# A change to a kernel

A Trainium2 kernel in Tile. Each change is traced through the code before it is run; then its result is given, and at the end why.

## The inputs

From the reference program:

~~~python
D_MODEL = 1024
BATCH = 1
SEQ = 1024
DEPTH = 1
CONV_CH = D_MODEL
CONV_WIDTH = 31
N_HEADS = 16
HEAD_DIM = 64
ATTN_DIM = N_HEADS * HEAD_DIM
DILATION_GROUPS = ((128, 1), (512, 4), (2048, 16))
ATTN_BLOCK = 128
D_FF = 2816
FFN_CONV_WIDTH = 3
EPS = 1e-6
SPLITS = (2 * CONV_CH, 2 * CONV_CH + ATTN_DIM, 2 * CONV_CH + 2 * ATTN_DIM, 2 * CONV_CH + 3 * ATTN_DIM)
IN_COLS = 2 * CONV_CH + 3 * ATTN_DIM + 2 * D_MODEL
kernel_name = "hybrid_conformer_conv_dilated_attn_block"
_drawn_inputs = setup_inputs
def setup_inputs(seed: int = 0) -> dict:
    key = jax.random.key(seed)
    ks = jax.random.split(key, 18)
    f32 = jnp.float32
    def nrm(k, shape, scale):
        return jax.random.normal(k, shape, f32) * scale
    return {
        'x': nrm(ks[0], (BATCH, SEQ, D_MODEL), 1.0),
        'norm1_g': 1.0 + nrm(ks[1], (DEPTH, D_MODEL), 0.1),
        'w_in': nrm(ks[2], (DEPTH, D_MODEL, IN_COLS), D_MODEL ** -0.5),
        'gate_b': nrm(ks[3], (DEPTH, 2 * D_MODEL), 0.02),
        'conv_w': nrm(ks[4], (DEPTH, CONV_WIDTH, CONV_CH), CONV_WIDTH ** -0.5),
        'conv_b': nrm(ks[5], (DEPTH, CONV_CH), 0.02),
        'conv_norm_g': 1.0 + nrm(ks[6], (DEPTH, CONV_CH), 0.1),
        'w_conv_out': nrm(ks[7], (DEPTH, CONV_CH, D_MODEL), CONV_CH ** -0.5),
        'q_norm_g': 1.0 + nrm(ks[8], (DEPTH, HEAD_DIM), 0.1),
        'k_norm_g': 1.0 + nrm(ks[9], (DEPTH, HEAD_DIM), 0.1),
        'w_attn_out': nrm(ks[10], (DEPTH, ATTN_DIM, D_MODEL), ATTN_DIM ** -0.5),
        'w_out': nrm(ks[11], (DEPTH, D_MODEL, D_MODEL), D_MODEL ** -0.5),
        'norm2_g': 1.0 + nrm(ks[12], (DEPTH, D_MODEL), 0.1),
        'w_up': nrm(ks[13], (DEPTH, D_MODEL, 2 * D_FF), D_MODEL ** -0.5),
        'ffn_conv_w': nrm(ks[14], (DEPTH, FFN_CONV_WIDTH, 2 * D_FF), FFN_CONV_WIDTH ** -0.5),
        'ffn_conv_b': nrm(ks[15], (DEPTH, 2 * D_FF), 0.02),
        'w_down': nrm(ks[16], (DEPTH, D_FF, D_MODEL), D_FF ** -0.5),
    }
def setup_inputs(seed=0):
    import zlib
    import numpy as np
    out = dict(_drawn_inputs(seed))
    spreads = {}
    factors = {'gate_b': 8.0, 'conv_b': 4.126, 'q_norm_g': 4.121, 'k_norm_g': 3.58, 'ffn_conv_b': 4.043}
    for name, (base, spread) in spreads.items():
        noise = np.random.default_rng([zlib.crc32(name.encode()), seed]).standard_normal(out[name].shape)
        drawn = base * np.exp(spread * noise) if base else spread * noise
        out[name] = __import__('jax').numpy.asarray(drawn.astype(out[name].dtype))
    for name, factor in factors.items():
        out[name] = (out[name] * factor).astype(out[name].dtype)
    return out
~~~

## The kernel

This version passes the check below. Parts that the changes do not touch are left out, as marked.

~~~python
from collections import deque
from contextlib import ExitStack
import numpy as np
import concourse.bass as bass
import concourse.bacc as bacc
import concourse.tile as tile
from concourse import mybir
from concourse.bass_utils import run_bass_kernel_spmd
from concourse.masks import make_identity
from concourse._compat import with_exitstack
F32 = mybir.dt.float32
F32R = mybir.dt.float32r
AF = mybir.ActivationFunctionType
ALU = mybir.AluOpType
AX = mybir.AxisListType
PSUM = bass.MemoryType.PSUM
DRAM = bass.MemoryType.DRAM
P = 128
D = 1024
T = 1024
KT = D // P
H = 16
DH = 64
DFF = 2816
FT = DFF // P
CW = 31
FW = 3
EPS = 1e-6
LAG = 3
FILL = (1.35, 3.05, 1.6, 1.7, 1.45, 2.7, 1.9, 2.0)
BACK = 5
SHARE = 0.6
COVER = (24, 8, 20)
BY_POOL = (3, 6)
EARLY = 2
WARM = 14
C_CW = 0
C_CB = C_CW + KT * CW
C_CG = C_CB + KT
C_GB = C_CG + KT
C_FW = C_GB + 2 * KT
C_FB = C_FW + 2 * FT * FW
C_QG = C_FB + 2 * FT
C_KG = C_QG + 1
C_N = C_KG + 1
@with_exitstack
def block_kernel(ctx: ExitStack, tc: tile.TileContext, x, xT, w_first, g1, g2, pack, mask,
                 w_ch, w_qkv, w_co, w_ao, w_o, w_up, w_down, out):
    nc = tc.nc
    act, dve, pool, pe, sp = nc.scalar, nc.vector, nc.gpsimd, nc.tensor, nc.sync
    cst = ctx.enter_context(tc.tile_pool(name="cst", bufs=1))
    wp = ctx.enter_context(tc.tile_pool(name="wp", bufs=1))
    psB = ctx.enter_context(tc.tile_pool(name="psB", bufs=4, space=PSUM))
    psA_cm = tc.tile_pool(name="psA", bufs=2, space=PSUM, reuse_waits="tile")
    psA = psA_cm.__enter__()
    dr = ctx.enter_context(tc.tile_pool(name="dr", bufs=1, space=DRAM))
    def big_ps(name):
        return psA.tile([P, T], F32, tag="A", name=name)
    def bank_ps(name):
        return psB.tile([P, 512], F32, tag="B", name=name)
    pk = cst.tile([P, C_N], F32, name="pk")
    ident = cst.tile([P, P], F32, name="ident")
    ones = cst.tile([P, P], F32, name="ones")
    mhalf = cst.tile([P, 8], F32, name="mhalf")
    qkg = cst.tile([P, 1], F32, name="qkg")
    def split(hi, lo, src, by=dve):
        act.activation(hi, src, AF.Copy)
        by.tensor_tensor(out=lo, in0=src, in1=hi.bitcast(F32), op=ALU.subtract)
    def stage(src, name):
        raw = wp.tile([P, 1024], F32, tag="raw", bufs=4, name=f"raw_{name}")
        sp.dma_start(raw.rearrange("p (a b) -> p a b", a=src.shape[1]) if len(src.shape) == 3 else raw, src)
        return raw
    def wsplit(src, name, by=dve):
        hi = wp.tile([P, 1024], F32R, tag="whi", bufs=4, name=f"hi_{name}")[:, : src.shape[1]]
        lo = wp.tile([P, 1024], F32R, tag="wlo", bufs=4, name=f"lo_{name}")[:, : src.shape[1]]
        split(hi, lo, src, by)
        return hi, lo
    def wpiece(src, name, raw=None, by=dve):
        raw = stage(src, name) if raw is None else raw
        hi, lo = wsplit(raw, name, by)
        if len(src.shape) == 3:
            hi = hi.rearrange("p (a b) -> p a b", a=src.shape[1])
            lo = lo.rearrange("p (a b) -> p a b", a=src.shape[1])
        return hi, lo
    def rstd_of(dst, ssq, n, tmp):
        dve.tensor_scalar(tmp, ssq, 1.0 / n, EPS, op0=ALU.mult, op1=ALU.add)
        pool.tensor_tensor(out=dst, in0=tmp, in1=mhalf[:, : tmp.shape[1]], op=ALU.pow)
    def rhs(actT, a, half, k):
        return actT(a, half, k) if callable(actT) else actT[a][half][:, k, :]
    def gemm_half(o, w, actT, half):
        hi, lo = w
        for k in range(KT):
            ah, al = rhs(actT, 0, half, k), rhs(actT, 1, half, k)
            pe.matmul(o, hi[:, k, :], ah, start=(k == 0), stop=False)
            pe.matmul(o, hi[:, k, :], al, start=False, stop=False)
            pe.matmul(o, lo[:, k, :], ah, start=False, stop=(k == KT - 1))
            yield
    def product(o, wh, wl, bh, bl, start):
        for k in range(4):
            pe.matmul(o, wh[:, k, :], bh[:, k, :], start=(start and k == 0), stop=False, skip_group_check=not start)
            pe.matmul(o, wh[:, k, :], bl[:, k, :], start=False, stop=False, skip_group_check=not start)
            end = pe.matmul(o, wl[:, k, :], bh[:, k, :], start=False, stop=(k == 3), skip_group_check=not start)
        return end
    def four(t):
        return t.rearrange("p (a b) -> p a b", b=P)
    def gemm_tok(ps, actT, wpieces, tt, low_last=False):
        half, c0 = tt // 4, (tt % 4) * P
        n = 0
        for part in ((0, 2), (1,)) if low_last else ((0, 1, 2),):
            for k in range(KT):
                hi, lo = wpieces[k // 2]
                ah = rhs(actT, 0, half, k)[:, c0 : c0 + P]
                al = rhs(actT, 1, half, k)[:, c0 : c0 + P]
                for i in part:
                    n += 1
                    l, r = ((ah, hi), (ah, lo), (al, hi))[i]
                    pe.matmul(ps, l, r[:, k % 2, :], start=(n == 1), stop=(n == 3 * KT))
    def spill(dst, src):
        sp.dma_start(dst.bitcast(F32), src.bitcast(F32))
    def fetch(dst, src):
        sp.dma_start(dst.bitcast(F32), src.bitcast(F32))
    dq = [[dr.tile([P, 4, T], F32R, name=f"dq{i}_{a}") for a in range(2)] for i in range(2)]
    dk = [[dr.tile([P, 4, T], F32R, name=f"dk{i}_{a}") for a in range(2)] for i in range(2)]
    dv = [dr.tile([P, 8, 8, P], F32R, name=f"dv{i}") for i in range(2)]
    dgate = [dr.tile([P, T], F32, name=f"dgate{i}") for i in range(16)]
    da = dr.tile([P, KT, T], F32, name="da")
    dain = [dr.tile([P, T], F32, name=f"dain{i}") for i in range(KT)]
    db12 = dr.tile([P, 2, 4, 512], F32R, name="db12")
    dya = [dr.tile([P, T], F32, name=f"dya{i}") for i in range(8)]
    do_ = dr.tile([P, KT, T], F32, name="do")
    dff = [dr.tile([P, T], F32, name=f"dff{i}") for i in range(FT)]
    dx2 = [dr.tile([P, D], F32, name=f"dx2_{i}") for i in range(8)]
    dform = [[dr.tile([P, 1024], F32R, name=f"dform{f}_{i}") for i in range(7)] for f in range(3)]
    HALVES = (slice(0, 512), slice(512, 1024))
    pieces = deque()
    count = [0, 0, 0]
    marks = [0, 0]
    def ask_piece(hi, lo, src):
        pieces.append((hi, lo, src, count[2]))
        count[0] += 1
    half_done = []
    def piece_low():
        while half_done:
            hi, lo, src = half_done.pop()
            dve.tensor_tensor(out=lo, in0=src, in1=hi.bitcast(F32), op=ALU.subtract)
            count[1] += 1
    def piece_high(age=0):
        if pieces and count[2] - pieces[0][3] >= age:
            hi, lo, src, _ = pieces.popleft()
            act.activation(hi, src, AF.Copy)
            half_done.append((hi, lo, src))
    def one_piece():
        piece_low()
        piece_high()
        piece_low()
    def side_steps(hT, da):
        aT = []
        uses = []
        def ask_weights(src, name):
            raw = stage(src, name)
            hi = wp.tile([P, 1024], F32R, tag="whi", bufs=4, name=f"hi_{name}")
            lo = wp.tile([P, 1024], F32R, tag="wlo", bufs=4, name=f"lo_{name}")
            for c in HALVES:
                ask_piece(hi[:, c], lo[:, c], raw[:, c])
            return [t.rearrange("p (a b) -> p a b", a=KT) for t in (hi, lo)]
        def ask_conv(half, k):
            raw = stage(da[:, k : k + 2, half * 512 : half * 512 + 512], f"a{half}{k}")
            for i, c in enumerate(HALVES):
                ask_piece(aT[0][half][:, k + i, :], aT[1][half][:, k + i, :], raw[:, c])
            marks[half] = count[0]
        def gate(c, half):
            def go(w):
                gp = bank_ps(f"gate_{c}_{half}")
                if c in turn and half == 1:
                    if not aT:
                        aT.extend(hb_tiles(hb1, "aT"))
                    ask_conv(0, 2 * turn.index(c))
                steps = gemm_half(gp, w, hT, half)
                for _ in range(KT - 1):
                    yield next(steps)
                next(steps)
                sg = cst.tile([P, 512], F32, tag="f2", bufs=2, name=f"gs_{c}_{half}")
                act.activation(sg, gp, AF.Identity, bias=pk[:, C_GB + c : C_GB + c + 1])
                sp.dma_start(dgate[c][:, half * 512 : half * 512 + 512], sg)
                yield
            uses.append((w_ch[16 + c], f"gt{c}", go))
        def conv_out(c, half):
            def go(w):
                if c < 4 and half == 0:
                    ask_conv(1, 2 * c)
                yp = bank_ps(f"ya_{c}_{half}")
                steps = gemm_half(yp, w, aT, half)
                for _ in range(KT - 1):
                    yield next(steps)
                next(steps)
                ya = cst.tile([P, 512], F32, tag="f2", bufs=2, name=f"ya_{c}_{half}")
                act.activation(ya, yp, AF.Copy)
                (sp if c < 4 else act).dma_start(dya[c][:, half * 512 : half * 512 + 512], ya)
                yield
            uses.append((w_co[c], f"co{c}", go))
        turn = range(12, 16)
        for c in range(EARLY, 12):
            for half in range(2):
                gate(c, half)
        for half in range(2):
            for c in turn:
                gate(c, half)
        for c0 in (0, 4):
            for half in range(2):
                for c in range(c0, c0 + 4):
                    conv_out(c, half)
        keys = list(dict.fromkeys(n for _, n, _ in uses))
        src = {n: w for w, n, _ in uses}
        last = {n: i for i, (_, n, _) in enumerate(uses)}
        got = {}
        for i, (_, n, go) in enumerate(uses):
            while len(got) < min(len(keys), keys.index(n) + 3):
                k = len(got)
                if k >= 4 and last[keys[k - 4]] >= i:
                    break
                w = ask_weights(src[keys[k]], keys[k])
                got[keys[k]] = w, count[0]
            w, need = got[n]
            if n.startswith("co"):
                need = max(need, marks[(i - 32 + 2 * EARLY) // 4 % 2])
            while count[1] < need:
                one_piece()
            yield from go(w)
    def load_split(dst, src, half, name, ks=range(0, KT, 2)):
        for k in ks:
            raw = stage(src[:, k : k + 2, half * 512 : half * 512 + 512], f"{name}{half}{k}")
            split(dst[0][half][:, k : k + 2, :], dst[1][half][:, k : k + 2, :],
                  raw.rearrange("p (a b) -> p a b", a=2))
    edge = ctx.enter_context(tc.tile_pool(name="edge", bufs=1, side="right"))
    edge.tile([P, 248], F32, name="edge")
    hb1_cm = tc.tile_pool(name="hb1", bufs=1, side="right", reuse_waits="tile")
    hb1 = hb1_cm.__enter__()
    def hb_tiles(pl, name):
        t = [[pl.tile([P, KT, 512], F32R, tag=f"hb{a}{h}", name=f"{name}{a}{h}") for a in range(2)]
             for h in range(2)]
        return [[t[h][a] for h in range(2)] for a in range(2)]
    pT_cm = tc.tile_pool(name="phT", bufs=1, side="right", reuse_waits="tile")
    pT = pT_cm.__enter__()
    with tc.tile_pool(name="ph0", bufs=1, reuse_waits="tile") as p0:
        tform = lambda n: pT.tile([P, 2, 4, 512], F32R, tag=n, name=f"h{n}")
        g1c = p0.tile([P, KT], F32, name="g1c")
        act.dma_start(g1c, g1)
        xk = [p0.tile([P, 4, T], F32, name=f"xk{i}") for i in range(2)]
        rows = p0.tile([P, T], F32, name="rows")
        st1 = p0.tile([P, 2, 8], F32, name="st1")
        hu = [[pT.tile([P, 4, T], F32R, tag=f"t{2 * a + i + 1}", name=f"hu{a}{i}") for i in range(2)] for a in range(2)]
        raw1 = [wp.tile([P, 4, 256], F32, tag="raw", bufs=4, name=f"raw1_{n}") for n in range(4)]
        for k0, k1 in ((0, 1), (1, 4), (4, 8)):
            act.dma_start(raw1[k0 // 4][:, k0 % 4 : (k1 - 1) % 4 + 1], w_first[0, :, k0:k1])
        for k in range(KT):
            sp.dma_start(xk[k // 4][:, k % 4], xT[k])
        xt = [hb1.tile([P, 4, T], F32, tag=f"hb{i}1", name=f"xt{i}") for i in range(2)]
        for tt in range(8):
            sp.dma_start(xt[tt // 4][:, tt % 4], x[tt * P : (tt + 1) * P, :])
            if tt in (4, 6):
                sp.dma_start(raw1[tt // 2], w_first[1, :, 2 * tt - 8 : 2 * tt - 4])
        sp.dma_start(pk, pack)
        pool.memset(ones, 1.0)
        make_identity(nc, ident)
        pool.memset(mhalf, -0.5)
        h0 = [hb1.tile([P, KT, 512], F32R, tag=f"hb{a}0", name=f"hT{a}0") for a in range(2)]
        upper = [None, None]
        def hT(a, half, k):
            return upper[k // 4][:, a, k % 4, :] if half else h0[a][:, k, :]
        halves = lambda ps: [ps[:, 0:512], ps[:, 512:1024]]
        sub, add, mul = ALU.subtract, ALU.add, ALU.mult
        tt_ = lambda o, a, b, op: dve.tensor_tensor(out=o, in0=a, in1=b, op=op)
        glu = {(0, half): halves(big_ps(f"glugv_0{half}")) for half in range(2)}
        whl = [[wp.tile([P, 4, 256], F32R, tag=t, bufs=4, name=f"{t}1_{n}") for t in ("whi", "wlo")] for n in range(4)]
        def first_high(c, i, ks):
            act.activation(whl[2 * c + i][0][:, ks], raw1[2 * c + i][:, ks], AF.Copy)
        def first_low(c, i, ks):
            tt_(whl[2 * c + i][1][:, ks], raw1[2 * c + i][:, ks], whl[2 * c + i][0][:, ks].bitcast(F32), sub)
        def first_steps(c, half, k, passes, whiches=(0, 1)):
            i, kk = k // 4, k % 4
            for wa, ha in passes:
                for which in whiches:
                    pe.matmul(glu[c, half][which], whl[2 * c + i][wa][:, kk, which * P : which * P + P],
                              hu[ha][i][:, kk, half * 512 : half * 512 + 512],
                              start=(k == 0 and (wa, ha) == (0, 0)), stop=(k == 7 and (wa, ha) == (0, 1)))
        def glu_end(c, half):
            hs = slice(half * 512, half * 512 + 512)
            sg = cst.tile([P, 512], F32, tag="f2", bufs=2, name=f"sg_{c}_{half}")
            tt_(sg, glu[c, half][0], rows[:, hs], mul)
            act.activation(sg, sg, AF.Sigmoid)
            tt_(sg, glu[c, half][1], sg, mul)
            tt_(sg, sg, rows[:, hs], mul)
            sp.dma_start(dain[c][:, hs], sg)
        view = lambda i, half: xk[i][:, :, half * 512 : half * 512 + 512]
        def b_split(i, half):
            if half:
                upper[i] = hb1.tile([P, 2, 4, 512], F32R, tag=f"hb{i}1", name=("b12", "b22")[i])
                hi, lo = upper[i][:, 0], upper[i][:, 1]
            else:
                hi, lo = (h0[a][:, 4 * i : 4 * i + 4] for a in range(2))
            return act.activation(hi, view(i, half), AF.Copy), tt_(lo, view(i, half), hi.bitcast(F32), sub)
        ENG = mybir.EngineType
        HH, HL, LH = ((0, 0),), ((0, 1),), ((1, 0),)
        with tc.manual_schedule(engines={ENG.Activation, ENG.DVE, ENG.PE}):
            warm = bank_ps("warm")
            for i in range(WARM):
                pe.matmul(warm[:, 0:P], ones, ones, start=True, stop=True)
            for k in range(KT):
                i, ks = k // 4, slice(k % 4, k % 4 + 1)
                first_high(0, i, ks)
                act.activation(hu[0][i][:, k % 4], xk[i][:, k % 4], AF.Copy, scale=g1c[:, k : k + 1])
                first_low(0, i, ks)
                dve.scalar_tensor_tensor(out=hu[1][i][:, k % 4], in0=xk[i][:, k % 4], scalar=g1c[:, k : k + 1],
                                         in1=hu[0][i][:, k % 4].bitcast(F32), op0=mul, op1=sub)
                for passes in (HH, LH, HL):
                    for half in range(2):
                        first_steps(0, half, k, passes)
            def square(tt):
                v = xt[tt // 4][:, tt % 4]
                if tt % 2:
                    dve.scalar_tensor_tensor(out=v, in0=v, scalar=1.0, in1=v, op0=mul, op1=mul,
                                             accum_out=st1[:, 0, tt : tt + 1])
                else:
                    act.activation(v, v, AF.Square, accum_out=st1[:, 0, tt : tt + 1])
            for tt in range(6):
                square(tt)
            every = slice(0, 4)
            for i in range(2):
                first_high(1, i, every)
                square(6 + i)
                first_low(1, i, every)
            rstd_of(st1[:, 1], st1[:, 0], D, st1[:, 0])
            early = [wpiece(w_ch[16 + c], f"gt{c}") for c in range(EARLY)]
            glu[1, 0] = [bank_ps(f"glugv_10{which}") for which in range(2)]
            for k in range(KT):
                first_steps(1, 0, k, HH + LH + HL, (0,))
            spread = [bank_ps(f"psr1_{half}") for half in range(2)]
            for tt in range(8):
                pe.transpose(spread[tt // 4][:, tt % 4 * P : tt % 4 * P + P],
                             st1[:, 1, tt : tt + 1].to_broadcast([P, P]), ident)
            for k in range(KT):
                first_steps(1, 0, k, HH + LH + HL, (1,))
            for half in range(2):
                act.activation(rows[:, half * 512 : half * 512 + 512], spread[half], AF.Copy)
            for k in range(KT):
                dve.scalar_tensor_tensor(out=xk[k // 4][:, k % 4], in0=xk[k // 4][:, k % 4], scalar=g1c[:, k : k + 1],
                                         in1=rows, op0=mul, op1=mul)
            b_split(0, 0)
            glu_end(1, 0)
            b_split(1, 0)
            glu[1, 1] = [bank_ps(f"glugv_11{which}") for which in range(2)]
            for which in range(2):
                for k in range(KT):
                    first_steps(1, 1, k, HH + LH + HL, (which,))
            b_split(0, 1)
            ends = b_split(1, 1)
        spill(db12, upper[0])
        def pair_weights(c):
            v = stage(w_ch[c], f"v{c}")
            return v, wsplit(v, f"v{c}", dve if c < 4 else pool)
        def pair_first(xz, w):
            for i, o in enumerate(xz):
                b = [h0[a][:, 4 * i : 4 * i + 4] for a in range(2)]
                product(o, four(w[0])[:, 4 * i : 4 * i + 4], four(w[1])[:, 4 * i : 4 * i + 4], *b, True)
        def pair_sums(c, v):
            g = stage(w_ch[8 + c], f"g{c}")
            s = wp.tile([P, 1024], F32, tag="raw", bufs=4, name=f"s12_{c}")
            a11, a12, a21, a22 = v[:, 0:512], v[:, 512:], g[:, 0:512], g[:, 512:]
            s1, s2 = s[:, 0:512], s[:, 512:]
            by = dve if c == 2 else pool
            add_ = lambda o, a, b, op: by.tensor_tensor(out=o, in0=a, in1=b, op=op)
            add_(s1, a21, a22, ALU.add)
            add_(s2, s1, a11, ALU.subtract)
            sw = wsplit(s, f"s12_{c}", by)
            add_(a21, a11, a21, ALU.subtract)
            gw = wsplit(g, f"s3g_{c}", by)
            add_(a12, a12, s2, ALU.subtract)
            return [four(t) for t in sw], [four(t) for t in gw], [four(t) for t in wsplit(a12, f"s4_{c}", by)]
        def early_gate(c, w, half):
            gp = bank_ps(f"gate_{c}_{half}")
            for _ in gemm_half(gp, w, hT, half):
                pass
            sg = cst.tile([P, 512], F32, tag="f2", bufs=2, name=f"gs_{c}_{half}")
            act.activation(sg, gp, AF.Identity, bias=pk[:, C_GB + c : C_GB + c + 1])
            sp.dma_start(dgate[c][:, half * 512 : half * 512 + 512], sg)
        with tc.issue_after(ends[0].ins), tc.issue_after(ends[1].ins):
            for c in range(EARLY):
                for half in range(2):
                    early_gate(c, early[c], half)
                if c == 0:
                    glu_end(0, 0)
                    glu_end(0, 1)
                    glu_end(1, 1)
            psA_cm.__exit__(None, None, None)
            psC_cm = tc.tile_pool(name="psC", bufs=1, space=PSUM, reuse_waits="tile")
            psC = psC_cm.__enter__()
            psT_cm = tc.tile_pool(name="psT", bufs=2, space=PSUM, reuse_waits="tile")
            psT = psT_cm.__enter__()
            turn_ps = lambda name: psT.tile([P, 512], F32, tag="qt", name=name)
            forms = {}
            def form_high(n, src):
                forms[n] = tform(n)
                act.activation(forms[n][:, 0], src, AF.Copy)
            def form_low(n, src):
                tt_(forms[n][:, 1], src, forms[n][:, 0].bitcast(F32), sub)
            r11, r21, r12, r22 = (view(i, half) for half in range(2) for i in range(2))
            tt_(r22, r22, r12, sub)
            tt_(r12, r12, r11, sub)
            tt_(r11, r22, r11, add)
            form_high("t2", r11)
            form_high("t1", r12)
            form_low("t2", r11)
            form_high("t3", r22)
            form_low("t1", r12)
            tt_(r21, r21, r11, sub)
            form_low("t3", r22)
            form_high("t4", r21)
            form_low("t4", r21)
        v1, w1 = pair_weights(2)
        xz1 = [turn_ps(f"uxz_1{i}") for i in range(2)]
        pair_first(xz1, w1)
        v2, w2 = pair_weights(3)
        xz2 = [bank_ps(f"uxz_2{i}") for i in range(2)]
        pair_first(xz2, w2)
        dve.tensor_tensor(out=qkg, in0=pk[:, C_QG : C_QG + 1], in1=pk[:, C_KG : C_KG + 1], op=ALU.mult)
        dve.tensor_scalar(qkg, qkg, DH ** -0.5, None, op0=ALU.mult)
        uring = hb1.tile([P, 2, 2, T], F32, tag="hb01", name="uring")
        fb = {n: (t[:, 0], t[:, 1]) for n, t in forms.items()}
        fb["b22"] = (upper[1][:, 0], upper[1][:, 1])
        def pair_rest(c, xz, sw, gw, s4):
            uv, ug = uring[:, c % 2, 0], uring[:, c % 2, 1]
            (X, Z), Y = xz, bank_ps(f"uy_{c}")
            p5 = cst.tile([P, 512], F32, tag="f2", bufs=2, name=f"up5_{c}")
            t0, t1 = slice(0, 512), slice(512, 1024)
            (sh, sl), (gh, gl) = sw, gw
            act.activation(uv[:, t0], X, AF.Copy)
            dve.tensor_tensor(out=uv[:, t0], in0=Z, in1=uv[:, t0], op=add)
            product(X, sh[:, 4:8], sl[:, 4:8], *fb["t2"], False)
            act.activation(uv[:, t1], X, AF.Copy)
            product(Y, sh[:, 0:4], sl[:, 0:4], *fb["t1"], True)
            act.activation(p5, Y, AF.Copy)
            product(X, gh[:, 0:4], gl[:, 0:4], *fb["t3"], False)
            dve.tensor_tensor(out=ug[:, t1], in0=X, in1=p5, op=add)
            product(Y, *s4, *fb["b22"], False)
            dve.tensor_tensor(out=uv[:, t1], in0=Y, in1=uv[:, t1], op=add)
            product(X, gh[:, 4:8], gl[:, 4:8], *fb["t4"], False)
            act.activation(ug[:, t0], X, AF.Sigmoid)
            act.activation(ug[:, t1], ug[:, t1], AF.Sigmoid)
            dve.tensor_tensor(out=uv, in0=uv, in1=ug, op=ALU.mult)
            sp.dma_start(dain[c], uv)
        ready = deque([(xz1, *pair_sums(2, v1))])
        for c in range(2, 8):
            pair_rest(c, *ready.popleft())
            if c == 2:
                ready.append((xz2, *pair_sums(3, v2)))
            elif c + 1 < 8:
                v, w = pair_weights(c + 1)
                xz = [(bank_ps if c % 2 == 0 else turn_ps)(f"uxz_{c + 1}{i}") for i in range(2)]
                pair_first(xz, w)
                ready.append((xz, *pair_sums(c + 1, v)))
    pT_cm.__exit__(None, None, None)
    with tc.tile_pool(name="ph1", bufs=1, reuse_waits="tile") as p1, ExitStack() as rest:
        pc = rest.enter_context(tc.tile_pool(name="phc", bufs=1, reuse_waits="tile"))
        p1a_cm = tc.tile_pool(name="ph1a", bufs=1, side="right", reuse_waits="tile")
        p1a = p1a_cm.__enter__()
        t4 = lambda name, dt=F32: p1a.tile([P, 1024], dt, tag="t4", bufs=3, name=name)
        upper[0] = hb1.tile([P, 2, 4, 512], F32R, tag="hb01", name="b12_again")
        fetch(upper[0], db12)
        sqacc = p1.tile([P, T], F32, tag="sqacc", bufs=1, name="sqacc")
        far = p1.tile([P, T], F32, name="prod0")
        apad = []
        for c in range(8):
            a = (p1 if c < 3 else pc).tile([P, CW - 1 + T], F32, name=f"apad_{c}")
            pool.memset(a[:, : CW - 1], 0.0)
            sp.dma_start(a[:, CW - 1 :], dain[c])
            apad.append(a)
        def conv_branch():
            part = pc.tile([P, T], F32, name="part")
            prods = [far, *(pc.tile([P, T], F32, name=f"prod{i}") for i in (1, 2))]
            w = lambda c, j: pk[:, C_CW + c * CW + j : C_CW + c * CW + j + 1]
            bias = lambda c: pk[:, C_CB + c : C_CB + c + 1]
            def by_pool(c):
                a = apad[c]
                act.activation(part, a[:, 0:T], AF.Identity, scale=w(c, 0), bias=bias(c))
                for j in range(1, CW):
                    act.activation(prods[j % 3], a[:, j : j + T], AF.Copy, scale=w(c, j))
                    pool.tensor_tensor(out=a[:, CW - 1 :] if j == CW - 1 else part, in0=prods[j % 3], in1=part,
                                       op=ALU.add)
            def by_dve(c):
                a = apad[c]
                work = psC.tile([P, T], F32, tag="C", name=f"work_{c}")
                dve.tensor_scalar(work, a[:, 0:T], w(c, 0), bias(c), op0=ALU.mult, op1=ALU.add)
                for j in range(1, CW):
                    dve.scalar_tensor_tensor(out=a[:, CW - 1 :] if j == CW - 1 else work, in0=a[:, j : j + T],
                                             scalar=w(c, j), in1=work, op0=ALU.mult, op1=ALU.add)
                return work
            def squares_in(c, sq):
                if c == 0:
                    act.activation(sqacc, apad[c][:, CW - 1 :], AF.Square)
                else:
                    act.activation(sq, apad[c][:, CW - 1 :], AF.Square)
                    dve.tensor_tensor(out=sqacc, in0=sqacc, in1=sq, op=ALU.add)
            for c in range(8):
                if c in BY_POOL:
                    by_pool(c)
                else:
                    squares_in(c, by_dve(c))
            for i, c in enumerate(BY_POOL):
                squares_in(c, prods[i % 2])
            return [a[:, CW - 1 :] for a in apad]
        sqs = [p1a.tile([P, 8, DH + 1], F32, name=f"sq_{i}") for i in range(2)]
        for t in sqs:
            pool.memset(t[:, :, DH:], EPS)
        def qkv_head(ch, tt, ps):
            kind, g8 = ch % 3, ch // 3
            psv = ps.rearrange("p (h d) -> p h d", h=8)
            if kind == 2:
                vt = t4(f"v_{ch}_{tt}", F32R).rearrange("p (h s d) -> p h s d", h=8, s=2)
                split(vt[:, :, 0, :], vt[:, :, 1, :], psv)
                spill(dv[g8][:, :, tt, :], vt.rearrange("p h s d -> p h (s d)"))
                return None
            sq = sqs[tt % 2]
            ss = p1.tile([P, 8], F32, tag="ss8", bufs=4, name=f"ss8_{ch}_{tt}")
            rs = p1.tile([P, 8], F32, tag="rs8", bufs=4, name=f"rs8_{ch}_{tt}")
            act.activation(sq[:, :, :DH], psv, AF.Square, scale=DH ** -0.5)
            dve.tensor_reduce(out=ss, in_=sq, axis=AX.X, op=ALU.add)
            pool.tensor_tensor(out=rs, in0=ss, in1=mhalf, op=ALU.pow)
            qn = p1a.tile([P, 512], F32, tag="qn", bufs=4, name=f"qn_{ch}_{tt}")
            dve.tensor_tensor(out=qn.rearrange("p (h d) -> p h d", h=8), in0=psv,
                              in1=rs.unsqueeze(2).to_broadcast([P, 8, DH]), op=ALU.mult)
            return ch, tt, qn
        def qkv_tail(ch, tt, qn):
            kind, g8 = ch % 3, ch // 3
            pt = turn_ps(f"qt_{ch}_{tt}")
            for j in range(4):
                pe.transpose(pt[:, j * P : (j + 1) * P], qn[:, j * P : (j + 1) * P], ident)
            qh = p1a.tile([P, 512], F32R, tag="qh", bufs=2, name=f"qh_{ch}_{tt}")
            ql = p1a.tile([P, 512], F32R, tag="ql", bufs=2, name=f"ql_{ch}_{tt}")
# ... lines 539 to 548 left out
        for ch in range(6):
            kind, g8 = ch % 3, ch // 3
            wpieces = [wpiece(w_qkv[kind * 2 + g8, :, 2 * j : 2 * j + 2, :], f"qkv{ch}_{j}", by=pool) for j in range(4)]
            for tt in range(8):
                ps = bank_ps(f"qkv_{ch}_{tt}")
# ... lines 554 to 559 left out
        assert all(t is None for t in tails)
        p1a_cm.__exit__(None, None, None)
        p2i_cm = tc.tile_pool(name="ph2i", bufs=1, side="right", reuse_waits="tile")
        p2i = p2i_cm.__enter__()
        def head(h):
            hp, r, g8 = h // 2, (h % 2) * DH, h // 8
            q = p2i.tile([P, T], F32R, tag="q", bufs=2, name=f"q_{h}")
            kh = p2i.tile([P, T], F32R, tag="kh", bufs=2, name=f"kh_{h}")
            kl = p2i.tile([P, T], F32R, tag="kl", bufs=2, name=f"kl_{h}")
            m = p2i.tile([P, T], F32, tag="m", bufs=2, name=f"m_{h}")
            for s in range(2):
                fetch(q[s * DH : (s + 1) * DH, :], dq[g8][s][r : r + DH, hp % 4, :])
                fetch(kh[s * DH : (s + 1) * DH, :], dk[g8][0][r : r + DH, hp % 4, :])
                fetch(kl[s * DH : (s + 1) * DH, :], dk[g8][1][r : r + DH, hp % 4, :])
            sp.dma_start(m, mask[h])
            return q, kh, kl, m
        tiles = {0: head(0)}
        gates = side_steps(hT, da)
        def cover(n):
            for _ in range(n):
                next(gates)
                one_piece()
# ... lines 582 to 586 left out
        rs8 = p1.tile([P, 8], F32, name="crs8")
        cs8 = p1.tile([P, 8], F32, name="css8")
# ... lines 589 to 604 left out
    psA = ctx.enter_context(tc.tile_pool(name="psA2", bufs=2, space=PSUM, reuse_waits="tile"))
    with tc.tile_pool(name="ph2", bufs=1, reuse_waits="tile") as p2:
        vals = {}
        def values(h):
            vals[h] = p2.tile([P, 8, P], F32R, tag="v", bufs=2, name=f"v_{h}")
            fetch(vals[h], dv[h // 8][:, h % 8, :, :])
        def score(h, tiles, i):
# ... lines 612 to 617 left out
            pt = p2.tile([P, nk], F32, tag=f"p{i}", bufs=1, name=f"p_{h}_{i}")
            st = p2.tile([P, 32], F32, tag="st", bufs=4, name=f"st_{h}_{i}")
# ... lines 620 to 623 left out
        def powers(pt, st):
            act.activation(pt, pt, AF.Exp, bias=st[:, 0:1], scale=-1.0, accum_out=st[:, 1:2])
        def share(pt, st):
            dve.reciprocal(st[:, 2:3], st[:, 1:2])
            pool.tensor_scalar(pt, pt, st[:, 2:3], 1.0, op0=ALU.mult, op1=ALU.mult)
        def flip(h, half, pts, kt):
            q0 = max(0, kt - half * 4)
            pp = bank_ps(f"pp_{h}_{half}_{kt}")
            for qb in range(q0, 4):
                pe.transpose(pp[:, qb * P : (qb + 1) * P], pts[qb][:, kt * P : (kt + 1) * P], ident)
            ph = p2.tile([P, 512], F32R, tag="ph", bufs=4, name=f"ph_{h}_{half}_{kt}")
            pl = p2.tile([P, 512], F32R, tag="pl", bufs=4, name=f"pl_{h}_{half}_{kt}")
            c = slice(q0 * P, 512)
            split(ph[:, c], pl[:, c], pp[:, c])
            return kt, ph, pl, c
        outs, opairs = {}, {}
        def weigh(h, half, v, kt, ph, pl, c):
            nkt = half * 4 + 4
            if kt == 0:
                outs[h, half] = bank_ps(f"o_{h}_{half}")
            o = outs[h, half]
            pe.matmul(o[:, c], v[:, kt, :], ph[:, c], start=(kt == 0), stop=False)
            pe.matmul(o[:, c], v[:, kt, :], pl[:, c], start=False, stop=(kt == nkt - 1))
            return (h, half) if kt == nkt - 1 else None
        def result(h, half):
            r = (h % 2) * DH
            if h % 2 == 0 and half == 0:
                opairs[h // 2] = p2.tile([P, T], F32, tag="op", bufs=2, name=f"op_{h}")
            opair, o = opairs[h // 2], outs.pop((h, half))
            cs = slice(half * 512, half * 512 + 512)
            tmp = p2.tile([P, 512], F32, tag="ot", bufs=2, name=f"ot_{h}_{half}")
            act.activation(tmp[r : r + DH, :], o[DH:P, :], AF.Copy)
            dve.tensor_tensor(out=opair[r : r + DH, cs], in0=o[0:DH, :], in1=tmp[r : r + DH, :], op=ALU.add)
            if h % 2 == 1:
                sp.dma_start(do_[:, h // 2, cs], opair[:, cs])
        credit = [0.0]
        def fill(n):
            credit[0] += n
            while credit[0] >= 1.0:
                credit[0] -= 1.0
                next(gates, None)
        slots = [(h, half, n) for h in range(H) for half in range(2) for n in range(4)]
# ... lines 666 to 668 left out
        ENG = mybir.EngineType
        with tc.manual_schedule(engines={ENG.Activation, ENG.DVE, ENG.PE}):
            pend = []
            for at in range(len(slots) + BACK + 1):
                count[2] += 1
                cur = slots[at] if at < len(slots) else None
                rate = FILL[at % 8] if cur else 4
                if cur is not None:
                    h, half, n = cur
# ... lines 678 to 710 left out
    hb2 = ctx.enter_context(tc.tile_pool(name="hb2", bufs=1, reuse_waits="tile"))
    p3_cm = tc.tile_pool(name="ph3", bufs=1, reuse_waits="tile")
    p3 = p3_cm.__enter__()
    if True:
# ... lines 715 to 719 left out
        gb2 = p3.tile([P, D], F32, name="gb2")
        sp.dma_start(gb2, bass.AP(tensor=g2.tensor, offset=g2.offset, ap=[[0, P], [1, D]]))
        def merge(c, w, half, between=None):
            cs = slice(half * 512, half * 512 + 512)
            gg = p3.tile([P, 3, 512], F32, tag="e", bufs=3, name=f"gg_{c}_{half}")
# ... lines 725 to 742 left out
        def wo_piece(j, i, behind=None):
            raw = stage(w_o[j, :, 2 * i : 2 * i + 2, :], f"wo{j}_{i}")
            hi = wp.tile([P, 1024], F32R, tag="whi", bufs=4, name=f"hi_wo{j}_{i}")
            lo = wp.tile([P, 1024], F32R, tag="wlo", bufs=4, name=f"lo_wo{j}_{i}")
            high_ = act.activation(hi, raw, AF.Copy)
            low_ = dve.tensor_tensor(out=lo, in0=raw, in1=hi.bitcast(F32), op=ALU.subtract)
            if behind is not None:
                behind.enter_context(tc.issue_after(high_.ins))
                behind.enter_context(tc.issue_after(low_.ins))
            return [t.rearrange("p (a b) -> p a b", a=2) for t in (hi, lo)]
        wo_first = []
        for c0 in (0, 4):
            ws = [wpiece(w_ao[c], f"ao{c}", ao_raw.pop(0) if ao_raw else None) for c in range(c0, c0 + 4)]
            for half in range(2):
                for c in range(c0, c0 + 4):
# ... lines 758 to 764 left out
        def forms_ahead(f):
            v = stage(w_up[f], f"fv{f}")
            r = hb2.tile([P, 4, 1024], F32R, tag="hb00" if f == 2 else "hb10", name=f"formr{f}")
            if f < 2:
                g = stage(w_up[FT + f], f"fg{f}")
                t = hb2.tile([P, 4, 1024], F32R, tag=f"hb{f}1", name=f"form{f}")
# ... lines 771 to 795 left out
        ss2 = p3.tile([P, 8, 2], F32, name="ss2")
        def transpose_raw(src, tt):
            th, c0 = tt // 4, (tt % 4) * P
            for kh in range(2):
                ps = bank_ps(f"tq_{tt}_{kh}")
                for j in range(4):
                    pe.transpose(ps[:, j * P : (j + 1) * P], src[:, 2 * kh, j * P : (j + 1) * P], ident)
                act.activation(raws[th][:, kh, :, c0 : c0 + P], ps.rearrange("p (a b) -> p a b", a=4), AF.Copy)
        def split_lefts():
            for kh in range(2):
                for q in (slice(0, 2), slice(2, 4)):
                    split(lefts[kh][:, 0, q, :], lefts[kh][:, 1, q, :], raws[0][:, kh, q, :])
        def wo_tile(j, tt, wpieces):
            x2 = p3.tile([P, 3, 512], F32, tag="e", bufs=3, name=f"x2_{j}_{tt}")
            sp.dma_start(x2[:, j], x[tt * P : (tt + 1) * P, j * 512 : j * 512 + 512])
            if j == 1:
                sp.dma_start(x2[:, 0], dx2[tt][:, 0:512])
            ps = bank_ps(f"wo_{j}_{tt}")
            gemm_tok(ps, mT, wpieces, tt)
            return x2, ps
        def wo_add(j, tt, x2, ps):
            dve.tensor_tensor(out=x2[:, j], in0=ps, in1=x2[:, j], op=ALU.add)
            sp.dma_start(dx2[tt][:, j * 512 : j * 512 + 512], x2[:, j])
            act.activation(ps, x2[:, j], AF.Square, accum_out=ss2[:, tt, j : j + 1])
        def wo_rstd(tt):
            s1 = p3.tile([P, 2], F32, tag="s1", bufs=2, name=f"s1_{tt}")
            dve.tensor_tensor(out=s1[:, 0:1], in0=ss2[:, tt, 0:1], in1=ss2[:, tt, 1:2], op=ALU.add)
            rstd_of(s1[:, 1:2], s1[:, 0:1], D, s1[:, 0:1])
            return s1
        def wo_scaled(x2, s1):
            dve.scalar_tensor_tensor(out=x2[:, 0:3:2], in0=x2[:, 0:2], scalar=s1[:, 1:2],
                                     in1=gb2.rearrange("p (a b) -> p a b", a=2), op0=ALU.mult, op1=ALU.mult)
# ... lines 828 to 833 left out
        raws = [hb2.tile([P, 2, 4, 512], F32, tag=f"hb{a}0", name=f"h2raw{a}") for a in range(2)]
        lefts = [hb2.tile([P, 2, 4, 512], F32R, tag=f"hb{a}1", name=f"h2left{a}") for a in range(2)]
# ... lines 836 to 845 left out
        def up_weights(f):
            v = stage(w_up[f], f"uv{f}")
            return v, wsplit(v, f"uv{f}")
        def up_half(o, w, i):
            product(o, four(w[0])[:, 4 * i : 4 * i + 4], four(w[1])[:, 4 * i : 4 * i + 4], *left[i], True)
        def up_first(f, w):
            xz = big_ps(f"xz_{f}")
            for i in range(2):
                up_half(xz[:, i * 512 : i * 512 + 512], w, i)
            return xz
        def up_sums(f, v):
            g = stage(w_up[FT + f], f"ug{f}")
            s = wp.tile([P, 1024], F32, tag="raw", bufs=4, name=f"s12_{f}")
            a11, a12, a21, a22 = v[:, 0:512], v[:, 512:], g[:, 0:512], g[:, 512:]
            s1, s2 = s[:, 0:512], s[:, 512:]
            dve.tensor_tensor(out=s1, in0=a21, in1=a22, op=ALU.add)
            dve.tensor_tensor(out=s2, in0=s1, in1=a11, op=ALU.subtract)
            sw = wsplit(s, f"s12_{f}")
            dve.tensor_tensor(out=a21, in0=a11, in1=a21, op=ALU.subtract)
            gw = wsplit(g, f"s3g_{f}")
            dve.tensor_tensor(out=a12, in0=a12, in1=s2, op=ALU.subtract)
            return [four(t) for t in sw], [four(t) for t in gw], a12
        def fetched(f, i, name):
            hi = wp.tile([P, 1024], F32R, tag="whi", bufs=4, name=f"hi_{name}{f}")
            lo = wp.tile([P, 1024], F32R, tag="wlo", bufs=4, name=f"lo_{name}{f}")
            fetch(hi, dform[f][i])
            fetch(lo, dform[f][i + 1])
            return hi, lo
        def fetched4(f):
            hi = wp.tile([P, 1024], F32R, tag="whi", bufs=4, name=f"hi_s4_{f}")[:, 0:512]
            lo = wp.tile([P, 1024], F32R, tag="wlo", bufs=4, name=f"lo_s4_{f}")[:, 0:512]
            fetch(hi, dform[f][4][:, 0:512])
            fetch(lo, dform[f][4][:, 512:])
            return hi, lo
        cols = (slice(0, 256), slice(256, 512))
        sub, add = ALU.subtract, ALU.add
        def high(n, src, q):
            act.activation(blocks[n][:, 0, :, q], src, AF.Copy)
        def low(n, src, q):
            dve.tensor_tensor(out=blocks[n][:, 1, :, q], in0=src, in1=blocks[n][:, 0, :, q].bitcast(F32), op=sub)
        ENG = mybir.EngineType
        with tc.manual_schedule(engines={ENG.Activation, ENG.DVE, ENG.PE}):
# ... lines 888 to 913 left out
            t1 = [view(wp.tile([P, 1024], F32, tag="raw", bufs=4, name=f"cb_t1_{i}")) for i in range(2)]
            xc = wp.tile([P, 1024], F32, tag="raw", bufs=4, name="xc")
            hb1_cm.__exit__(None, None, None)
            p4r_cm = tc.tile_pool(name="ph4r", bufs=1, side="right", reuse_waits="tile")
            p4r = p4r_cm.__enter__()
            t3 = [view(p4r.tile([P, 1024], F32, tag="st", bufs=2, name=f"cb_t3_{i}")) for i in range(2)]
            blocks = {n: p4r.tile([P, 2, 4, 512], F32R, name=f"blk_{n}") for n in ("t1", "t3", "t2")}
# ... lines 921 to 939 left out
            p4_cm = tc.tile_pool(name="ph4", bufs=1, reuse_waits="tile")
            p4 = p4_cm.__enter__()
            for n in ("b22", "t4"):
                blocks[n] = p4.tile([P, 2, 4, 512], F32R, name=f"blk_{n}")
# ... lines 944 to 963 left out
            X, Z = xz0[:, 0:512], xz0[:, 512:1024]
            Y = bank_ps("y_0")
            product(Y, sh[:, 0:4], sl[:, 0:4], *blk["t1"], True)
            p5 = cst.tile([P, 512], F32, tag="f2", bufs=2, name="p5_0")
# ... lines 968 to 977 left out
            u0 = hb2.tile([P, 4, T], F32, tag="hb00", name="u_0")
# ... lines 979 to 988 left out
    if True:
# ... lines 990 to 1002 left out
        def up_rest(f, xz, sw, gw, s4):
            u = hb2.tile([P, 4, T], F32, tag=f"hb{f % 2}0", name=f"u_{f}")
            uv, ug = u[:, 0], u[:, 1]
            p5 = cst.tile([P, 512], F32, tag="f2", bufs=2, name=f"p5_{f}")
            X, Z = xz if f == 2 else (xz[:, 0:512], xz[:, 512:1024])
            Y = bank_ps(f"y_{f}")
# ... lines 1009 to 1025 left out
        HF, G = FT // 2, 2
        groups = [range(f, min(f + G, HF)) for f in range(0, HF, G)]
        def wload(k, j, fs, pl):
            raw = pl.tile([P, G * 512], F32, tag="raw" if pl is wp else "wr", bufs=4,
                          name=f"wr{k}{j}_{fs[0]}")[:, : len(fs) * 512]
            sp.dma_start(raw.rearrange("p (f d) -> p f d", d=512),
                         w_down[k * HF + fs[0] : k * HF + fs[-1] + 1, :, j * 512 : j * 512 + 512].rearrange("f p d -> p f d"))
            return raw
        early, rooms, rooms0 = [], [], []
        for f in range(FT):
            if f == FT - 1:
                for a, fs in enumerate(groups[:2]):
                    e = hb2.tile([P, 4, 1024], F32R, tag=f"hb{a}1", name=f"early{a}")
# ... lines 1039 to 1042 left out
                    split(e[:, 1], e[:, 2], e[:, 0].bitcast(F32))
                    early.append((e[:, 1], e[:, 2]))
                split(*rooms, wload(0, 0, groups[1], wp))
                split(*rooms0, wload(0, 0, groups[0], wp))
# ... lines 1047 to 1059 left out
    with tc.tile_pool(name="ph5", bufs=1, reuse_waits="tile") as p5_:
        keep3 = {}
        xs_ = [big_ps(f"dx_{n}") for n in range(2)]
        X = [t[:, h * 512 : h * 512 + 512] for t in xs_ for h in range(2)]
        Y = [bank_ps(f"dy_{n}") for n in range(4)]
        def gload(k, half, fs, dst=None):
            raw = dst if dst is not None else p5_.tile([P, G * 512], F32, tag="gr", bufs=4, name=f"gr{k}{half}_{fs[0]}")
            for i, f in enumerate(fs):
                sp.dma_start(raw[:, i * 512 : i * 512 + 512], dff[k * HF + f][:, half * 512 : half * 512 + 512])
            return raw[:, : len(fs) * 512]
        def gsplit(src, name):
            n = src.shape[1]
            hi = p5_.tile([P, G * 512], F32R, tag="gh", bufs=4, name=f"gh_{name}")[:, :n]
            lo = p5_.tile([P, G * 512], F32R, tag="gl", bufs=4, name=f"gl_{name}")[:, :n]
            split(hi, lo, src)
            return hi, lo
        def mac(banks, g, w, nf, start, stop, only=None):
            (gh, gl), (wh, wl) = g, w
            for n in range(4) if only is None else only:
                for i in range(nf):
                    c = slice(i * 512 + n * P, i * 512 + n * P + P)
                    d = slice(i * 512, i * 512 + 512)
                    for m, (a, b) in enumerate(((gh, wh), (gh, wl), (gl, wh))):
                        pe.matmul(banks[n], a[:, c], b[:, d], start=(start and i == 0 and m == 0),
                                  stop=(stop and i == nf - 1 and m == 2), skip_group_check=True)
        sub, add = ALU.subtract, ALU.add
        tt = lambda o, a, b, op: dve.tensor_tensor(out=o, in0=a, in1=b, op=op)
        def residual(half, n, j):
            r = p5_.tile([P, 512], F32, tag="res", bufs=4, name=f"res_{half}_{n}_{j}")
            sp.dma_start(r, dx2[half * 4 + n][:, j * 512 : j * 512 + 512])
            return r
        def hold(name, banks, rs):
            for n in range(4):
                tt(keep3[name][n], banks[n], rs[n], add)
        first2 = []
        for fs in groups:
# ... lines 1096 to 1099 left out
            with tc.issue_after(last_u.ins) if fs is groups[-2] else ExitStack():
                g = early.pop(0) if early else gsplit(gload(0, 0, fs), f"b11_{fs[0]}")
                first2.append((g, rooms0 if fs is groups[0] else rooms if fs is groups[1] else wsplit(w, f"a11_{fs[0]}")))
            if fs is groups[1]:
# ... lines 1104 to 1108 left out
        def emit(o, half, n, j):
            sp.dma_start(out[(half * 4 + n) * P : (half * 4 + n + 1) * P, j * 512 : j * 512 + 512], o)
        ha = hb2.tile([P, 8, 512], F32, tag="hb01", name="held_a")
        hb = hb2.tile([P, 8, 512], F32, tag="hb11", name="held_b")
# ... lines 1113 to 1115 left out
        SP = 8 * 512
        kept = {n: (hb2.tile([P, SP], F32, tag=f"hb{i}0", name=f"{n}a"), p5_.tile([P, HF * 512 - SP], F32, name=f"{n}b"))
                for i, n in enumerate(("s2", "t2"))}
        def part(n, fs):
            a, b = fs[0] * 512, (fs[-1] + 1) * 512
            return kept[n][0][:, a:b] if b <= SP else kept[n][1][:, a - SP : b - SP]
# ... lines 1122 to 1149 left out
        def finish(name, banks, half, j, n):
            k = keep3[name][n]
            tt(k, banks[n], k, add)
            emit(k, half, n, j)
# ... lines 1154 to 1182 left out
_NAMES = ["x", "xT", "w_first", "g1", "g2", "pack", "mask", "w_ch", "w_qkv", "w_co", "w_ao", "w_o", "w_up", "w_down"]
def _mask():
    dist = np.arange(P)[:, None] + 896 - np.arange(T)[None, :]
    cnt = ((dist <= 128).astype(np.int64) + ((dist % 4 == 0) & (dist <= 512)) + (dist % 16 == 0)) * (dist >= 0)
    base = np.where(cnt > 0, np.log(np.maximum(cnt, 1)), 0.0)
    slopes = 2.0 ** (-8.0 * np.arange(1, H + 1) / H)
    m = base[None] - slopes[:, None, None] * dist[None]
    return np.where(cnt[None] > 0, m, -1e30).astype(np.float32)
def _layout(a):
# ... lines 1192 to 1198 left out
    pack = np.concatenate([
# ... lines 1200 to 1203 left out
        np.tile(a["q_norm_g"][0], 2)[:, None], np.tile(a["k_norm_g"][0], 2)[:, None],
    ], axis=1)
    return {
# ... lines 1207 to 1212 left out
        "mask": _mask(),
        "w_ch": np.concatenate([col(w_in[:, :2048], 16), col(w_in[:, 5120:], 16)]),
        "w_qkv": row(w_in[:, 2048:5120], 6),
        "w_co": col(a["w_conv_out"][0], 8),
# ... lines 1217 to 1221 left out
def kernel(**inputs):
    arrays = _layout(inputs)
    nc = bacc.Bacc("TRN2", target_bir_lowering=False, num_devices=1, dynamic_dma_scratch_size=1024)
    args = [nc.dram_tensor(n, arrays[n].shape, mybir.dt.from_np(arrays[n].dtype), kind="ExternalInput").ap()
            for n in _NAMES]
    out = nc.dram_tensor("out", (T, D), F32, kind="ExternalOutput").ap()
    with tile.TileContext(nc, schedule_with_timeline_sim=True) as tc:
        block_kernel(tc, *args, out)
    r = run_bass_kernel_spmd(nc, [arrays], core_ids=[0])
    return r.results[0]["out"].reshape(1, T, D)
~~~

## The check

Each version is built for the chip and then run in the instruction-level simulator with its race detector on. The run must end, and the outputs must be finite and agree with the reference within bounds. A version can fail by a data race, a semaphore race, a deadlock, NaN or inf, wrong values, a read of memory that it has not written, or a refusal by the build. The simulator fills memory that was never written with NaN and refuses most reads of bytes that still belong to an earlier tile. Tile gives a tile its slot at its first write; tiles of one tag take their slots in the order in which the code first writes them, while other ready work may be reordered; a deadlock over slots is found when the kernel is built.

## Change 1, to the kernel above

~~~diff
--- before.py
+++ after.py
@@ -27,12 +27,12 @@
 FW = 3
 EPS = 1e-6
 LAG = 3
-FILL = (1.35, 3.05, 1.6, 1.7, 1.45, 2.7, 1.9, 2.0)
+FILL = (1.30, 2.94, 1.56, 1.64, 1.38, 2.59, 1.82, 1.90)
 BACK = 5
 SHARE = 0.6
 COVER = (24, 8, 20)
 BY_POOL = (3, 6)
-EARLY = 2
+EARLY = 3
 WARM = 14
 C_CW = 0
 C_CB = C_CW + KT * CW
~~~

### Trace

1. The hunk changes two constants.
   - `FILL` drops from a sum of 15.75 to 15.13. It feeds `fill(n)`, which draws steps from `gates`.
   - `EARLY` goes from 2 to 3. It sets the list `early` (tags `raw`, `whi`, `wlo`, 4 slots each), the `early_gate` loop, the start of `range(EARLY, 12)` in `side_steps`, and the index `(i - 32 + 2 * EARLY)`.

2. Index in `side_steps`. The gate uses number (12-3)*2 + 8 = 26, and conv uses begin at i = 26. The expression gives (26 - 32 + 6)//4 % 2 = 0 for i = 26..29 and 1 for i = 30..33, then 0 and 1 again. That matches the halves of `for c0 in (0, 4): for half in range(2)`. This closes.

3. Who writes `dgate[2]`? `early_gate(2, early[2], half)` writes both halves, and `side_steps` starts at channel 3. All 16 gates are written once each. This closes.

4. Step counts. Each use yields 8 times. Previously there were 44 uses, 352 yields; now there are 42 uses, 336 yields, so 16 fewer. Sixteen rounds of FILL gave 252 and now give about 242, so about 10 fewer. `next(gates, None)` tolerates exhaustion. `cover` uses a bare `next`, but it runs at the start of the generator. The code around the slot loop is partly left out. No fault is visible here.

5. Slots of `whi`. `whl` names four tiles per tag. First writes follow the code:
   - `first_high(0, i, ks)` writes whi1_0 and whi1_1.
   - `first_high(1, i, every)` writes whi1_2 and whi1_3.

   All four slots are then taken. `first_low` does the same for `wlo`.

6. Question: does each early piece find a slot? The line `early = [wpiece(w_ch[16 + c], f"gt{c}") for c in range(EARLY)]` stands after those writes.
   - hi_gt0 needs the slot of whi1_0. Its last reader is `first_steps(0, half, k, passes)`, which PE issues earlier in the block.
   - hi_gt1 needs the slot of whi1_1, with the same readers, already placed.
   - hi_gt2 is the fifth live claimant. Candidates are whi1_2, whi1_3, hi_gt0 and hi_gt1.

7. Who frees those candidates? whi1_2 and whi1_3 are read by `first_steps(1, 0, ...)` and last by `first_steps(1, 1, k, HH + LH + HL, (which,))`. hi_gt0 and hi_gt1 are read by `early_gate`, later still under `tc.issue_after(ends[0].ins)`. Whichever slot is picked, hi_gt2 waits at least for the `first_steps(1, 1, ...)` matmuls.

8. Could ACT step over that wait? The whole stretch lies in `tc.manual_schedule(engines={ENG.Activation, ENG.DVE, ENG.PE})`, so these engines keep the written order. The `act.activation(hi, src, AF.Copy)` for gt2 precedes the `act.activation(rows[...], spread[half], AF.Copy)` pair, the Sigmoid in `glu_end(1, 0)`, and `b_split`.

9. Can PE reach `first_steps(1, 1, ...)` without those ACT instructions? psB has 4 banks. `warm` takes one and is then dead. glugv_100, psr1_0, psr1_1 and glugv_101 follow in first-write order; four live tiles fill the tag once warm's bank is reused. glugv_110 needs a fifth claim.
   - The spread banks are released only by the ACT copies into `rows`.
   - glugv_10x are released only by `glu_end(1, 0)`, whose DVE products read `rows`.

   Both lie behind hi_gt2 on ACT.

10. The cycle: ACT's hi_gt2 waits for the release of whi1_2 (or a later one). That release waits for PE's `first_steps(1, 1, ...)`. Those matmuls need a psB bank, and the bank needs ACT's copy into `rows`, which is queued after hi_gt2. With EARLY = 2 the third claim did not exist: the two pieces used exactly the two slots freed by channel 0.

11. Remaining tags. For `raw`, raw_gt2 takes the slot of raw1_2, whose readers `first_high(1, 0, every)` and `first_low(1, 0, every)` are already placed, so it closes. For `wlo`, lo_gt2 on DVE meets the same obstacle as `whi`, ahead of the `xk` rescaling and `glu_end(1, 0)`. That is a second edge of the same kind.

12. Weighing. Index, gate coverage and the raw slots hold. The extra early weight piece has no free `whi`/`wlo` slot until matmuls that depend on later ACT work in a fixed order. This cycle does not depend on timing, and it stands before any value could go wrong. The forecast is a deadlock over slots, found when the kernel is built.

Verdict before the run: it deadlocks (chance of passing: 3 in 100).

### Result

The version deadlocked.

~~~text
DeadlockException: Deadlock detected!
Tile hi_gt2_412 (needed by I-414, InstActivation from kernel.py::67) is waiting for a slot of tag 'whi' of pool 'wp' (bufs=4); all of that tag's slots are held by hi_gt0_400, hi_gt1_406, whi1_2_235, whi1_3_237.
Tile s12_2_832 (needed by I-833, InstTensorTensor from kernel.py::371) is waiting for a slot of tag 'raw' of pool 'wp' (bufs=4); all of that tag's slots are held by raw_g2_830, raw_gt2_410, raw_v2_763, raw_v3_795.
Tile glugv_110_496 (needed by I-498, InstMatmult from kernel.py::283) is waiting for a slot of tag 'B' of pool 'psB' (bufs=4); all of that tag's slots are held by glugv_100_416, glugv_101_417, psr1_0_442, psr1_1_443.
If the tiles on a line above must be live at the same time, raise bufs= for their tag or give some of them another tag.
  line 1228, in kernel: with tile.TileContext(nc, schedule_with_timeline_sim=True) as tc:
~~~

## Trying a fix

Step 10 found this cycle: hi_gt2 waits behind hi_gt0, hi_gt1, whi1_2 and whi1_3, while glugv_110 waits behind psr1_0, psr1_1, glugv_100 and glugv_101. The s12_2 line is its downstream effect through raw_gt2. The third split must follow first_steps(1, 1, ...).

~~~diff
--- before.py
+++ after.py
@@ -331,5 +331,5 @@
                 first_low(1, i, every)
             rstd_of(st1[:, 1], st1[:, 0], D, st1[:, 0])
-            early = [wpiece(w_ch[16 + c], f"gt{c}") for c in range(EARLY)]
+            early = [wpiece(w_ch[16 + c], f"gt{c}") for c in range(2)]
             glu[1, 0] = [bank_ps(f"glugv_10{which}") for which in range(2)]
             for k in range(KT):
@@ -355,4 +355,5 @@
             b_split(0, 1)
             ends = b_split(1, 1)
+            early += [wpiece(w_ch[16 + c], f"gt{c}") for c in range(2, EARLY)]
         spill(db12, upper[0])
         def pair_weights(c):
~~~

The row copies and glu_end(1, 0) now precede the gt2 split, so PE can finish channel 1 and release whi1_2 and wlo1_2. Then v2 can take the channel 1 slot left over, and v3 the slots of gt0. The raw ring also closes, since gt2 frees its slot for s12_2. EARLY and FILL stay as changed. The remaining risk lies in the left-out slot loop, which now has 16 fewer gate steps; no printed count fails there. Chance of passing: 87 in 100.

The patched version passed the check.

The run confirms, for the check, that moving the third split later removes the deadlock; the patched version was not run on a chip. The patch cures the fault and keeps `EARLY = 3`, the third early gate and the new `FILL`. It gives up splitting the `gt2` weight ahead of the channel 1 work. Right after the loop over `first_steps(1, 1, ...)` is another place by the code, untested.

## Why change 1 failed

The deciding rule has two parts: slots of one tag go out in first-write order, as the check states, and `tc.manual_schedule(...)` in the code fixes the order of Activation, DVE and PE. A write there that waits for a slot therefore holds back all later work on its engine inside the same `tc.manual_schedule(...)` block, including work that the slot's release needs.

`EARLY = 2` protected the passing kernel.

On a chip. The build stops while the instructions are being ordered, so no program exists and nothing reaches a chip.

The trace in hindsight. Steps 6 to 10 decided it, and they hold. The recount agrees: 44 to 42 uses, 352 to 336 yields, 252 to about 242 over sixteen rounds of `FILL`, index 0 at i = 26.

Step 11's `lo_gt2` obstacle on `wlo` is not named by the message. The patched version does not have it, since the same move puts that split after `b_split(1, 1)`. Step 4 rested partly on the left-out slot loop; the patched version keeps the new `FILL` and index and settles that doubt for the check.

To carry over. When a count that sizes a prefetch inside a manually ordered block grows, count the tag's slots at the added write, and follow each holder's last reader through its own waits, those for PSUM banks included, to see whether it needs work queued behind that write.
